# A change to a kernel

A Trainium2 kernel in raw Bass. Each change is traced through the code before it is run; then its result is given, and at the end why.

## The inputs

From the reference program:

~~~python
D_MODEL = 1024
BATCH = 1
SEQ = 128
DEPTH = 2
DEC_BATCH = 1
DEC_SEQ = 512
PAST_LEN = 128
GRID_W = 64
HEAD_DIM = 64
N_HEADS = D_MODEL // HEAD_DIM
H_RET = N_HEADS // 2
H_NA = N_HEADS - H_RET
RET_DK = HEAD_DIM
RET_DV = HEAD_DIM
RET_CHUNK = 128
WIN_R = 8
WIN_C = 16
NA_QB = 16
NA_KBW = NA_QB + WIN_C
NA_NCB = GRID_W // NA_QB
MLA_HEADS = N_HEADS
MLA_Q_LORA = 384
MLA_KV_LORA = 256
MLA_NOPE = 64
MLA_ROPE = 32
MLA_V = 64
MLA_SCALE = (MLA_NOPE + MLA_ROPE) ** -0.5
ROPE_BASE = 10000.0
D_FF = 4 * D_MODEL
Q_BLOCK = 128
N_A_LAYERS = (DEPTH + 1) // 2
N_C_LAYERS = DEPTH // 2
EPS = 1e-6
NEG_INF = -1e30
AC_IN = 2 * H_RET * RET_DK + 2 * H_RET * RET_DV + 3 * H_NA * HEAD_DIM
AC_OUT = H_RET * RET_DV + H_NA * HEAD_DIM
C_IN = MLA_Q_LORA + MLA_KV_LORA + MLA_ROPE
kernel_name = 'hybrid_retention_na_mla_flow_step'
~~~

The reference program's inputs, by name, type and shape:

~~~text
x_prompt: float32 [1, 128, 1024]
x_sample: float32 [1, 512, 1024]
state_ret_fwd: float32 [1, 1, 8, 64, 64]
state_ret_bwd: float32 [1, 1, 8, 64, 64]
cache_na_k: float32 [1, 1, 8, 128, 64]
cache_na_v: float32 [1, 1, 8, 128, 64]
cache_mla_ckv: float32 [1, 1, 128, 256]
cache_mla_kpe: float32 [1, 1, 128, 32]
c: float32 [1, 1024]
c_ctx: float32 [1024]
w_ada: float32 [2, 1024, 6144]
b_ada: float32 [2, 6144]
norm_gains: float32 [2, 4, 1024]
w_mlp_in: float32 [2, 1024, 4096]
w_mlp_out: float32 [2, 4096, 1024]
w_in_ac: float32 [1, 1024, 3584]
w_out_ac: float32 [1, 1024, 1024]
ret_decay_fwd: float32 [1, 8]
ret_decay_bwd: float32 [1, 8]
na_rpb: float32 [1, 8, 15, 31]
w_in_c: float32 [1, 1024, 672]
mla_q_norm: float32 [1, 384]
mla_kv_norm: float32 [1, 256]
w_uq: float32 [1, 384, 1536]
w_uk: float32 [1, 256, 1024]
w_uv: float32 [1, 256, 1024]
w_out_c: float32 [1, 1024, 1024]
~~~

## The kernel

This version passes the check below. Parts that the changes do not touch are left out, as marked.

~~~python
from contextlib import ExitStack
import concourse.bass as bass
from concourse import mybir
F32 = mybir.dt.float32
F32R = mybir.dt.float32r
ALU = mybir.AluOpType
ACT = mybir.ActivationFunctionType
AX = mybir.AxisListType
P = 128
D = 1024
KD = D // P
TL, TC = 512, 128
T = TL + TC
NP = 128
HALF = T // 2
ROWS, GRID_W = 8, 64
BLK = P // ROWS
NB = TL // P
HD = 64
NH = 8
NH_MLA = 16
KW = 32
NKEY = KW * ROWS
RPB_R, RPB_C = 15, 31
KQ, KKV = 3, 2
ROPE = 32
# ... lines 27 to 30 left out
MLA_SCALE = 96 ** -0.5
# ... lines 32 to 34 left out
PIECE = 1024
SHIFT1, SCALE1, GATE1, SHIFT2, SCALE2, GATE2 = range(6)
A1, G1, A2, G2 = range(4)
ROW_GAIN, ROW_C, ROW_CTX, ROW_QN, ROW_KVN, VROWS = 0, 64, 72, 80, 83, 85
NORMS = (("in0", KD), ("y0a", KD), ("in0m", KD), ("y0m", KD), ("in1", KD), ("cq", KQ), ("ckv", KKV),
         ("y1a", KD), ("in1m", KD), ("y1m", KD))
PIECES = (("ac", 20), ("rv", 4), ("nv", 4), ("out0", 8), ("mlp0", 16 * NCH), ("in_c", 6),
          ("uq", 8), ("uk", 2), ("uv", 2), ("out1", 8), ("mlp1", 16 * NCH))
UNITS = (("ac", 20, "a"), ("out0", 8, "d"), ("mlp0", 16 * NCH, None), ("in_c", 6, "a"), ("uq", 16, "ad"),
# ... lines 44 to 65 left out
PIECE_AT = first_of(PIECES)
UNIT_AT = first_of(UNITS)
EVAC = evacuations()
MOD_NO = {"in0": 0, "in0m": 1, "in1": 2, "in1m": 3}
N_NA = NH * (NB + 1)
N_MLA = NH_MLA * (NB + 1)
ADA_W = 256
N_ADA = 2 * 6 * D // ADA_W
ADA_RING = 3
# ... lines 75 to 81 stand in the diff
    top = ExitStack()
    with top:
        def sem(name):
            return top.enter_context(nc.semaphore(name))
        def sb(name, shape, dt=F32, stack=top):
            return stack.enter_context(nc.sbuf_tensor(name, shape, dt))
        def lay(offset, *rows):
            with ExitStack() as s:
                if offset:
                    sb(f"pad{len(pads)}", [P, offset * 256], stack=s)
                    pads.append(offset)
                return [sb(name, shape, dt, s) for name, shape, dt in rows]
        pads = []
        ps = top.enter_context(nc.psum_tensor("ps", [P, 8, 512], F32))
# ... lines 96 to 101 left out
        ident = sb("ident", [P, P])
        ones = sb("ones", [P, P])
        gnb = sb("gnb", [P, P])
        vecT = sb("vecT", [P, VROWS])
        badaT = sb("badaT", [P, 2, 48])
        mod = sb("mod", [P, 2, 48, 2])
        coef = sb("coef", [P, 2, 4, KD, 2])
        csil, cexp = sb("csil", [P, KD, 2]), sb("cexp", [P, 16])
        dec, lg, kpos, kdec = sb("dec", [P, 16]), sb("lg", [P, 8, 16]), sb("kpos", [P, 2]), sb("kdec", [P, 2, NH])
# ... lines 111 to 116 stand in the diff
        w_hi = sb("w_hi", [P, 2, PIECE], F32R)
        w_lo = sb("w_lo", [P, 2, PIECE], F32R)
        xtok, vrow, brow = lay(0, ("xtok", [P, 5, D], F32), ("vrow", [VROWS, P], F32), ("brow", [96, P], F32))
        ada_a, modrow_a = lay(64, ("ada_a", [P, ADA_RING, KD, ADA_W], F32), ("modrow_a", [2, 2, ADA_W], F32))
        ada_b, modrow_b = lay(44, ("ada_b", [P, ADA_RING, KD, ADA_W], F32), ("modrow_b", [2, 2, ADA_W], F32))
        ada_c, modrow_c = lay(112, ("ada_c", [P, ADA_RING, KD, ADA_W], F32), ("modrow_c", [2, 2, ADA_W], F32))
        ada_d, modrow_d = lay(100, ("ada_d", [P, ADA_RING, KD, ADA_W], F32), ("modrow_d", [2, 2, ADA_W], F32))
        oT, kzn, kz, rv, gate, nv, hA_hi, hA_lo = lay(
# ... lines 125 to 151 stand in the diff
        const_in, rows_in, x_in = sem("const_in"), sem("rows_in"), sem("x_in")
        ada_in = [sem(f"ada_in{n}") for n in range(ADA_RING)]
        decay_in, dist_in = sem("decay_in"), sem("dist_in")
        w_in = [sem(f"w_in{n}") for n in range(STAGE)]
        ret_in, na_in, na_bias_in, mla_in = sem("ret_in"), sem("na_in"), sem("na_bias_in"), sem("mla_in")
        stored = sem("stored")
        w_hi_done, w_lo_done = sem("w_hi_done"), sem("w_lo_done")
        unit_done, act_evac, dve_evac = sem("unit_done"), sem("act_evac"), sem("dve_evac")
# ... lines 160 to 165 left out
        v_done, v_out = sem("v_done"), sem("v_out")
# ... lines 167 to 170 left out
        g_exp, g_done, gn_mm, gn_cen, gn_sq, gn_var, gn_root, gn_done = [
            sem(n) for n in ("g_exp", "g_done", "gn_mm", "gn_cen", "gn_sq", "gn_var", "gn_root", "gn_done")]
        bias_zero, bm_done, past_t, past_out, nk_t, nk_out, nvs_done = [
            sem(n) for n in ("bias_zero", "bm_done", "past_t", "past_out", "nk_t", "nk_out", "nvs_done")]
# ... lines 175 to 178 left out
        cn_full, cn_hi, cn_lo = sem("cn_full"), sem("cn_hi"), sem("cn_lo")
        pc_t, pc_out, tok_t, tok_out, kmas_done, km_rope, qrope_done, vm_done, vm_out, km_zero, ctx_rope = [
            sem(n) for n in ("pc_t", "pc_out", "tok_t", "tok_out", "kmas_done", "km_rope", "qrope_done", "vm_done",
# ... lines 182 to 185 left out
        class Chain:
            def __init__(self, engine, name):
                self.engine, self.sem, self.n, self.at = engine, sem(name), 0, 0
            def link(self, instruction):
                self.n += 1
                instruction.then_inc(self.sem, 1)
                self.engine.wait_ge(self.sem, self.at + self.n)
        w_ac = i["w_in_ac"][0].rearrange("(k p) m -> p k m", p=P)
        mats = {
# ... lines 195 to 205 left out
        def piece_source(name, j):
# ... lines 207 to 211 left out
                return w_ac[:, 2 * j:2 * j + 2, c:c + 512]
            if name == "in_c":
                return mats[name][:, :, P * j:min(P * (j + 1), 704)]
# ... lines 215 to 221 stand in the diff
                    return mlp_in[layer][:, :, P * (CH * c + j):P * (CH * c + j + 1)]
                return mlp_out[layer][:, CH * c:CH * (c + 1), P * (j - CH):P * (j - CH + 1)]
            return mats[name][:, :, P * j:P * (j + 1)]
# ... lines 225 to 237 left out
        def piece_used(n):
            name = [x for x, k in PIECES if PIECE_AT[x] <= n][-1]
            j = n - PIECE_AT[name]
# ... lines 241 to 249 stand in the diff
        def act_split(act, n, at=0):
            if isinstance(at, int) and n + at >= PIECE_AT["end"]:
                return
            width = piece_width(n)
            act.wait_ge(w_in[n % STAGE], 16 * (n // STAGE + 1) + at * (16 // STAGE))
            if n >= 2:
                used, count = piece_used(n - 2)
                act.wait_ge(used, count + at)
            nc.scalar.activation(w_hi[:, n % 2, 0:width], stage[:, n % STAGE, 0:width], ACT.Copy)\
                .then_inc(w_hi_done, 1)
        def dve_split(dve, n, at=0):
            if isinstance(at, int) and n + at >= PIECE_AT["end"]:
                return
            width = piece_width(n)
            dve.wait_ge(w_hi_done, n + 1 + at)
            nc.vector.tensor_tensor(w_lo[:, n % 2, 0:width], stage[:, n % STAGE, 0:width],
                                    w_hi[:, n % 2, 0:width].bitcast(F32), ALU.subtract).then_inc(w_lo_done, 1)
# ... lines 267 to 278 left out
        o_hi = [x[:, 0:T] for x in o_tiles]
        o_lo = [x[:, T:2 * T] for x in o_tiles]
# ... lines 281 to 289 stand in the diff
        def _(sp):
            def load_piece(name, j):
                n = PIECE_AT[name] + j
                src = piece_source(name, j)
                if n >= STAGE:
                    sp.wait_ge(w_lo_done, n - STAGE + 1)
                dst = stage[:, n % STAGE, 0:piece_width(n)].rearrange("p (k m) -> p k m", k=src.shape[1])
                sp.dma_start(dst, src).then_inc(w_in[n % STAGE], 16)
            def load_pieces(name):
                for j in range(dict(PIECES)[name]):
                    load_piece(name, j)
            def load_mlp(layer):
                first = PIECE_AT[f"mlp{layer}"]
                with sp.Fori(0, NCH) as c:
                    for j in range(2 * CH):
                        n = first + j
                        sp.wait_ge(w_lo_done, n - STAGE + 1 + c * (2 * CH))
# ... lines 307 to 312 left out
            sp.dma_start(ident[:], i["c_ident"]).then_inc(const_in, 16)
# ... lines 314 to 327 left out
            sp.dma_start(xtok[:, NB, :], i["x_prompt"][0]).then_inc(x_in, 16)
            sp.dma_start(kpos[:], i["c_kpos"]).then_inc(decay_in, 16)
            sp.dma_start(dec[:, 0:8], i["ret_decay_fwd"].to_broadcast([P, NH])).then_inc(decay_in, 16)
            sp.dma_start(dec[:, 8:16], i["ret_decay_bwd"].to_broadcast([P, NH])).then_inc(decay_in, 16)
# ... lines 332 to 342 left out
            sp.wait_ge(v_done, 8)
            sp.dma_start(tpos[:], i["c_tpos"]).then_inc(ret_in, 16)
            sp.dma_start(state[0:64], i["state_ret_fwd"][0, 0].rearrange("h k v -> k h v")).then_inc(ret_in, 16)
# ... lines 346 to 351 stand in the diff
            sp.wait_ge(stored, 32)
            sp.wait_ge(ret_out, NH)
# ... lines 354 to 366 stand in the diff
            sp.dma_start(o["new_na_k"][0, 0].rearrange("h t d -> t h d"), nkt[:]).then_inc(stored, 16)
            for j in range(STAGE, 8):
                load_piece("out0", j)
# ... lines 370 to 372 left out
            sp.wait_ge(unit_done, UNIT_AT["in_c"])
            sp.wait_ge(ada_done, ADA_AT["out1"])
            sp.dma_start(pastc[:, 0:256], i["cache_mla_ckv"][0, 0]).then_inc(mla_in, 16)
            sp.dma_start(pastc[:, 256:288], i["cache_mla_kpe"][0, 0]).then_inc(mla_in, 16)
# ... lines 377 to 387 stand in the diff
            for g in range(2):
                sp.wait_ge(y_out, 4 * g + 4)
                cols = slice(512 * g, 512 * (g + 1))
                for r in range(ROWS):
                    dst = o["y_sample"][0, r * GRID_W:(r + 1) * GRID_W, cols].rearrange("(b c) d -> c b d", b=NB)
                    sp.dma_start(dst, ytok[r:P:ROWS, 0:NB, cols]).then_inc(stored, 16)
                sp.dma_start(o["y_prompt"][0, :, cols], ytok[:, NB, cols]).then_inc(stored, 16)
            sp.wait_ge(stored, 16 * 24)
        @block.tensor
        def _(pe):
            mm = nc.tensor.matmul
            def free_pair(g, at=0):
                if g >= 2:
                    a, d = EVAC[g - 2]
                    if a:
                        pe.wait_ge(act_evac, a + at)
                    if d:
                        pe.wait_ge(dve_evac, d + at)
            def unit(g, n, k_tiles, m, x_hi, x_lo, at=0, half_at=0, ready=None, base=0, wide=None):
                wide = wide or m
                pe.wait_ge(w_lo_done, n + 1 + at)
# ... lines 409 to 435 left out
            def spread_root(name):
                no = NORM_NO[name]
                pe.wait_ge(rs_ready, no + 1)
                for b in range(5):
                    last = mm(spread(name)[:, P * b:P * (b + 1)], rs[:, no % 2, b:b + 1].to_broadcast([P, P]),
                              ident[:], start=True, stop=True)
                last.then_inc(rstd_done, 1)
# ... lines 443 to 501 left out
            for part in range(2):
# ... lines 503 to 506 left out
                for j in range(4):
                    n = PIECE_AT["rv"] + 4 * part + j
                    pe.wait_ge(w_lo_done, n + 1)
                    for b in range(5):
                        for kk in range(2):
                            k = 2 * j + kk
                            xh, xl = [x[:, k, P * b:P * (b + 1)] for x in (hA_hi, hA_lo)]
                            wh, wl = [w[:, n % 2, 512 * kk:512 * (kk + 1)] for w in (w_hi, w_lo)]
# ... lines 515 to 658 left out
            def mlp(layer):
                g0, n0 = UNIT_AT[f"mlp{layer}"], PIECE_AT[f"mlp{layer}"]
# ... lines 661 to 676 left out
            g0, n0 = UNIT_AT["in_c"], PIECE_AT["in_c"]
# ... lines 678 to 680 left out
            nc.tensor.transpose(ps[0:ROPE, 7, 0:P], pastc[:, 256:288], ident[:]).then_inc(pc_t, 1)
            for j in range(6):
                unit(g0 + j, n0 + j, KD, P if j < 5 else 64, hM_hi, hM_lo, ready=h_ready("in1") if j == 0 else None)
                if j == 3:
                    pe.wait_ge(pc_out, 1)
                    sum_squares("cq")
# ... lines 687 to 710 stand in the diff
                        mm(out, wl, xh, start=k == 0, stop=False)
# ... lines 712 to 725 stand in the diff
                    mm(out, xl, wh, start=False, stop=False)
                    last = mm(out, xh, wh, start=False, stop=k == KKV - 1)
# ... lines 728 to 733 stand in the diff
                if b < NB:
                    for s in range(2):
                        last = mm(ps[:, 2 * (t % 2) + s, 0:HALF], q, km[:, h, HALF * s:HALF * (s + 1)],
# ... lines 737 to 748 left out
            def mla_values(t):
# ... lines 750 to 754 left out
                for j, kt in enumerate(tiles):
                    last = mm(ps[0:HD, 6 + t % 2, 0:P], vm[:, kt, HD * h:HD * (h + 1)],
                              pTM[:, t % 2, P * j:P * (j + 1)], start=j == 0, stop=j == len(tiles) - 1)
# ... lines 758 to 764 stand in the diff
                    mla_scores(t)
                if 2 <= t < N_MLA + 2:
# ... lines 767 to 774 left out
            pe.wait_ge(dve_evac, EVAC[-1][1])
# ... lines 776 to 784 left out
        def _(act):
# ... lines 786 to 828 left out
            def mod_rows(n):
# ... lines 830 to 833 left out
                f(modrow[:, n % 2, :], ps[0:2, n % 2, 0:ADA_W], ACT.Copy).then_inc(modrow_done, 1)
            act.wait_ge(rows_out, 1)
            f(cexp[:], vecT[:, ROW_C:ROW_C + 16], ACT.Exp, scale=-1.0).then_inc(c_exp, 1)
# ... lines 837 to 850 left out
            for j in range(20):
                act_split(act, j + 1)
                act.wait_ge(unit_done, j + 1)
# ... lines 854 to 861 left out
                elif kind == 3:
                    last = f(two(oT[:, 4 + m, :]), src, ACT.Copy, scale=HD ** -0.5)
                else:
# ... lines 865 to 870 stand in the diff
                    act.wait_ge(decay_arg, 1)
                    f(lg[:, 2, :], lg[:, 1, :], ACT.Ln).then_inc(decay_exp, 1)
                    act.wait_ge(decay_arg, 2)
                    f(kdec[:], kdec[:], ACT.Exp).then_inc(decay_exp, 1)
# ... lines 875 to 878 left out
            def ret_copy(h):
# ... lines 880 to 882 left out
                f(oT[rows, h // 2, TL:T], ps[0:64, 7, 0:P], ACT.Copy).then_inc(ret_out, 1)
            for h in range(NH):
# ... lines 885 to 891 left out
                f(dmat[:, h % 2, :], dmat[:, h % 2, :], ACT.Exp).then_inc(d_exp, 1)
# ... lines 893 to 895 left out
            for h in range(NH):
                act.wait_ge(fin_done, h + 1)
                f(fin[:, h, :], ps[:, 2 + h % 2, 0:HD], ACT.Copy).then_inc(fin_out, 1)
            act.wait_ge(kd_done, NH)
# ... lines 900 to 910 stand in the diff
                s = gn_step(n)
                if s is None:
                    continue
                if s % 2 == 0:
                    act.wait_ge(gn_cen, s // 2 + 1)
                    f(sq[:, 0, :], nt[:, 0, :], ACT.Square).then_inc(gn_sq, 1)
# ... lines 917 to 919 left out
            for m in range(4):
                act.wait_ge(past_t, m + 1)
                f(kzn[0:64, 2 * m, T:T + NP], ps[0:64, m, 0:P], ACT.Copy)
                f(kzn[64:P, 2 * m + 1, T:T + NP], ps[64:P, m, 0:P], ACT.Copy).then_inc(past_out, 1)
            for h in range(NH):
                act.wait_ge(nk_t, h + 1)
                c = HD * (h % 2)
                f(nkt[:, h, :], ps[:, 4 + h % 4, c:c + HD], ACT.Copy).then_inc(nk_out, 1)
            def na_exp(t):
# ... lines 929 to 933 left out
                f(pA[:, e, 0:w], s32[:, t % 2, 0:w], ACT.Exp, bias=smA[:, 1, e:e + 1],
                  accum_out=smA[:, 2, e:e + 1]).then_inc(na_e, 1)
            def na_copy(t):
# ... lines 937 to 940 left out
                f(pTA[:, t % 2, 0:w], ps[:, 2 + t % 2, 0:w], ACT.Copy).then_inc(na_pt, 1)
# ... lines 942 to 946 left out
            def mlp(layer):
                g0, n0 = UNIT_AT[f"mlp{layer}"], PIECE_AT[f"mlp{layer}"]
                base = layer * NCH * CH
                def chunk(c):
                    at, half = c * (2 * CH), c * CH
                    for j in range(2 * CH):
                        act_split(act, n0 + j + 1, at)
                        if j < CH:
# ... lines 955 to 957 left out
                            f(two(r32[:, j % 2, :]), pair(g0 + j), ACT.Relu).then_inc(act_evac, 1)
                            act.wait_ge(act_evac, EVAC[g0][0] + j + half)
# ... lines 960 to 969 left out
            for k in range(KD):
                f(h2_hi[:, k, :], oT[:, k, :], ACT.Copy).then_inc(o_hi_done, 1)
# ... lines 972 to 984 left out
            for k in range(KKV):
                f(ckn[:, k, TL:TL + NP], ps[:, 6, P * k:P * (k + 1)], ACT.Copy)
            act.wait_ge(km_zero, 1)
            f(kmas[96:P, TL:TL + NP], ps[0:ROPE, 7, 0:P], ACT.Copy).then_inc(pc_out, 1)
# ... lines 989 to 994 stand in the diff
                if j < 5:
                    act.wait_ge(act_evac, EVAC[g][0])
                    square("cq" if j < KQ else "ckv", j % KQ, cT[:, j, :])
# ... lines 998 to 1010 stand in the diff
                if h % 2 == 0:
                    act_split(act, PIECE_AT["uq"] + h // 2 + 1)
                act.wait_ge(unit_done, g + 1)
                if h == 0:
# ... lines 1015 to 1023 stand in the diff
            act.wait_ge(qrope_done, NH_MLA)
# ... lines 1025 to 1036 stand in the diff
                act.wait_ge(m_max, t + 1)
                if t >= 3:
                    act.wait_ge(m_t, t - 2)
# ... lines 1040 to 1046 left out
            def mla_copy(t):
                act.wait_ge(m_t, t + 1)
                if t >= 2:
                    act.wait_ge(m_pv, t - 1)
                w = T if t % 5 < NB else TC
                src = ps[:, 4:6, :].rearrange("p n c -> p (n c)")
# ... lines 1053 to 1058 stand in the diff
                if t < N_MLA:
                    mla_exp(t)
                if t >= 2:
# ... lines 1062 to 1077 left out
            for k in range(KD):
                act.wait_ge(y_t, k + 1)
                src = ps[:, 2 * (k % 2):2 * (k % 2) + 2, :].rearrange("p n c -> p (n c)")[:, 0:T]
                f(ytok[:, :, P * k:P * (k + 1)], src.rearrange("p (b f) -> p b f", b=5), ACT.Copy).then_inc(y_out, 1)
        @block.vector
        def _(dve):
            chain = Chain(dve, "dve_chain")
            link = chain.link
            tt, ts, stt = nc.vector.tensor_tensor, nc.vector.tensor_scalar, nc.vector.scalar_tensor_tensor
# ... lines 1087 to 1090 left out
            def spread_ready(name):
                dve.wait_ge(rstd_done, NORM_NO[name] + 1)
                return spread(name)
# ... lines 1094 to 1119 left out
            def mod_columns(n):
# ... lines 1121 to 1128 left out
                if c % 4 == 3 and which is not None:
                    dve.wait_ge(mod_out, n + 1)
                    part = c // 4
                    for g in range(2):
                        gain = vecT[:, ROW_GAIN + 32 * layer + 8 * which:ROW_GAIN + 32 * layer + 8 * which + 8]
# ... lines 1134 to 1169 left out
            ts(w, w, 1e-30, None, ALU.max).then_inc(decay_arg, 1)
# ... lines 1171 to 1186 left out
            for s_ in range(2):
                last = ts(kdec[:, s_, :], out[:, 8 * s_:8 * s_ + 8], kpos[:, s_:s_ + 1], None, ALU.mult)
            last.then_inc(decay_arg, 1)
            back = lg[:, 0, 0:8]
# ... lines 1191 to 1196 stand in the diff
                    for n in range(25, 29):
                        dve_split(dve, n)
                dve.wait_ge(v_done, 4 * part + 4)
# ... lines 1200 to 1208 left out
            for h in range(NH):
# ... lines 1210 to 1224 left out
                for kt in range(5):
                    dve.wait_ge(rs_done, 5 * h + kt + 1)
                    if kt < NB:
                        c = ROWS * (48 - BLK * kt)
                        tt(sd[:, kt, :], ps[:, kt, :], dmat[:, h % 2, c:c + TL], ALU.mult).then_inc(sd_done, 1)
                    else:
                        tt(sd[:, 4, 0:P], ps[:, 6, 0:P], dmat[:, h % 2, 896:1024], ALU.mult).then_inc(sd_done, 1)
            dve.wait_ge(decay_exp, 3)
            for h in range(NH):
# ... lines 1234 to 1237 left out
                for s_ in range(2):
                    last = ts(kd[:, h % 2, HD * s_:HD * (s_ + 1)], ps[:, h % 2, c:c + HD], kdec[:, s_, h:h + 1], None,
                              ALU.mult)
                last.then_inc(kd_done, 1)
# ... lines 1242 to 1253 stand in the diff
                m = s // 2
                if s % 2 == 0:
                    if m:
                        dve.wait_ge(gn_done, m)
                    else:
                        dve.wait_ge(g_done, 4)
                    dve.wait_ge(gn_mm, 2 * m + 1)
                    tt(two(nt[:, 0, :]), two(oT[:, m, :]), ps[:, 4:6, 0:HALF], ALU.subtract).then_inc(gn_cen, 1)
                else:
                    dve.wait_ge(gn_mm, 2 * m + 2)
                    ts(two(rstd[:]), ps[:, 6:8, 0:HALF], EPS, None, ALU.add).then_inc(gn_var, 1)
# ... lines 1265 to 1267 left out
                    tt(oT[:, m, :], nt[:, 0, :], gate[:, m, :], ALU.mult).then_inc(gn_done, 1)
# ... lines 1269 to 1274 left out
            def na_rowmax(t):
# ... lines 1276 to 1278 left out
                if t % 10 < 8:
                    dve.wait_ge(bm_done, n + 1)
                    add = bm[:, n % 2, :]
                else:
                    add = bm[:, 0, NKEY:NKEY + NP]
# ... lines 1284 to 1314 left out
            def mlp(layer):
                g0, n0 = UNIT_AT[f"mlp{layer}"], PIECE_AT[f"mlp{layer}"]
                base = layer * NCH * CH
                dve.wait_ge(y_zero, layer + 1)
                def chunk(c):
                    at, half = c * (2 * CH), c * CH
                    for j in range(2 * CH):
# ... lines 1322 to 1330 left out
                        else:
                            dve.wait_ge(unit_done, g0 + j + 1 + at)
                            y = two(yT[:, j - CH, :])
                            tt(y, y, pair(g0 + j), ALU.add).then_inc(dve_evac, 1)
# ... lines 1335 to 1354 left out
            for k in range(KQ):
                if k >= 2:
                    dve.wait_ge(cn_lo, k - 1)
                link(tt(nt[:, k % 2, :], cT[:, k, :], rstd_q, ALU.mult))
# ... lines 1359 to 1379 stand in the diff
                    dve.wait_ge(qrope_done, h)
                for s_, (a, b) in enumerate(((0, HALF), (HALF, TL))):
# ... lines 1382 to 1385 left out
                dve.wait_ge(dve_evac, EVAC[g][1])
                tt(qm[64:96, h, 0:TL], rt[64:96, 0, :], rt[64:96, 1, :], ALU.add).then_inc(qrope_done, 1)
            dve_split(dve, PIECE_AT["uk"] + 1)
            dve_split(dve, PIECE_AT["uv"])
            dve_split(dve, PIECE_AT["uv"] + 1)
            for j in range(12):
# ... lines 1392 to 1398 stand in the diff
                dve.wait_ge(m_s, t + 1)
                if t >= 2:
# ... lines 1401 to 1404 left out
            def mla_norm(t):
# ... lines 1406 to 1408 left out
                ts(pM[:, e, 0:w], pM[:, e, 0:w], smM[:, 2, e:e + 1], None, ALU.mult).then_inc(m_p, 1)
            def mla_store(t):
# ... lines 1411 to 1413 left out
                nc.vector.tensor_copy(qm[rows, h, P * b:P * (b + 1)], ps[0:64, 6 + t % 2, 0:P]).then_inc(m_out, 1)
# ... lines 1415 to 1427 left out
        def _(pool):
# ... lines 1429 to 1433 left out
            nc.gpsimd.memset(gnb[0:64, 0:64], 1.0 / HD).then_inc(filled, 1)
            nc.gpsimd.memset(gnb[64:P, 64:P], 1.0 / HD).then_inc(filled, 1)
# ... lines 1436 to 1439 left out
            def add_squares(name):
                for k in range(1, NORM_K[name] - 1):
# ... lines 1442 to 1444 left out
                    sub(rstd[:], rstd[:], sq[:, k % 2, :], ALU.add).then_inc(added, 1)
            add_squares("in0")
            def low_parts(name, hi, lo):
                for k in range(KD):
# ... lines 1449 to 1459 stand in the diff
                m, b, h = n // 8, n % 8 // 2, 2 * (n // 8) + n % 2
                if n >= 2:
                    pool.wait_ge(na_max, 10 * ((n - 2) // 8) + (n - 2) % 8 + 1)
                u = (16, 8, 8, 0)[b]
                sub(bm[:, n % 2, 0:NKEY].rearrange("p (c r) -> p c r", r=ROWS),
                    bias[:, h, :, u:u + KW].rearrange("p r c -> p c r"),
                    mask[:, b, :].rearrange("p (c r) -> p c r", r=ROWS), ALU.add).then_inc(bm_done, 1)
# ... lines 1467 to 1479 left out
            nc.gpsimd.memset(kmas[64:P, :], 0.0).then_inc(km_zero, 1)
            pool.wait_ge(km_zero, 1)
            add_squares("cq")
            for k in range(KQ):
                pool.wait_ge(cn_hi, k + 1)
                sub(cq_lo[:, k, :], nt[:, k % 2, :], cq_hi[:, k, :].bitcast(F32), ALU.subtract).then_inc(cn_lo, 1)
            for k in range(KKV):
                pool.wait_ge(cn_hi, KQ + k + 1)
                sub(ck_lo[:, k, :], ckn[:, k, :], ck_hi[:, k, :].bitcast(F32), ALU.subtract).then_inc(cn_lo, 1)
            pool.wait_ge(cn_lo, KQ + KKV)
# ... lines 1490 to 1520 left out
def shape_constants():
# ... lines 1522 to 1531 left out
    tpos = np.broadcast_to(np.stack([time + 1, TL - time]), (P, 2, TL)).astype(np.float32)
    kpos = np.stack([P - 1 - part, part], axis=1).astype(np.float32)
    mask = np.zeros((P, NB, KW, ROWS), np.float32)
# ... lines 1535 to 1547 left out
    rope = np.concatenate([cos, sin, cos * MLA_SCALE, sin * MLA_SCALE]).astype(np.float32)
# ... lines 1549 to 1571 left out
~~~

## The check

Each version is built for the chip and then run in the instruction-level simulator with its race detector on. The run must end, and the outputs must be finite and agree with the reference within bounds. A version can fail by a data race, a semaphore race, a deadlock, NaN or inf, wrong values, a read of memory that it has not written, or a refusal by the build. The simulator fills memory that was never written with NaN and refuses most reads of bytes that still belong to an earlier tile.

## Change 1, to the kernel above

~~~diff
--- before.py
+++ after.py
@@ -75,7 +75,8 @@
 ADA_PARTS = (("start", 13), ("group", 14), ("out0", 7), ("mlp0", 7), ("out1", 7))
 ADA_AT = first_of(ADA_PARTS)
 ADA_SPLIT = ADA_AT["group"]
-GN_FIRST = 4
+GN_FIRST = 1
+GATE_AT = (12, 14, 16, 18)
 FIRST_KEY = (0, 64, 192, 256)
 SPAN = ((0, TL), (TL, T))
 def build(nc, i, o):
@@ -111,6 +112,7 @@
         rstd = sb("rstd", [P, T])
         rs = sb("rs", [P, 2, 5])
         eps = sb("eps", [P, 1])
+        smM = sb("smM", [P, 3, 3])
         sq = sb("sq", [P, 2, T])
         nt = sb("nt", [P, 2, T])
         stage = sb("stage", [P, STAGE, PIECE])
@@ -125,27 +127,29 @@
             0, ("oT", [P, KD, T], F32), ("kzn", [P, NH, T + NP], F32), ("kz", [P, NH, T], F32),
             ("rv", [P, 5, 512], F32), ("gate", [P, 4, T], F32), ("nv", [P, 5, 512], F32),
             ("hA_hi", [P, KD, T], F32R), ("hA_lo", [P, KD, T], F32R))
-        dmat, tpos, edec, qE, sd, state, kd, fin = lay(
-            94, ("dmat", [P, 2, 1024], F32), ("tpos", [P, 2, TL], F32),
-            ("edec", [P, 2, TL], F32), ("qE", [P, 2, TL], F32), ("sd", [P, 5, 512], F32),
+        dmat, tpos, sd, state, kd, fin = lay(
+            94, ("dmat", [P, 2, 1024], F32), ("tpos", [P, 2, TL], F32), ("sd", [P, 5, 512], F32),
             ("state", [P, NH, HD], F32), ("kd", [P, 2, P], F32), ("fin", [P, NH, HD], F32))
+        edec, qE = sq[:, :, 0:TL], nt[:, :, 0:TL]
         [dist] = lay(134, ("dist", [P, 1024], F32))
-        bias, mask, bm, kpast, vpast, s32, pA, pTA, smA, nkt, nvs = lay(
-            94, ("bias", [P, NH, ROWS, 48], F32), ("mask", [P, NB, NKEY], F32), ("bm", [P, 2, NKEY + NP], F32),
-            ("kpast", [P, NH, HD], F32), ("vpast", [P, NH, HD], F32), ("s32", [P, 2, 384], F32),
+        mask, bm, kpast, vpast, pA, pTA, smA, nkt, nvs = lay(
+            94, ("mask", [P, NB, NKEY], F32), ("bm", [P, 2, NKEY + NP], F32),
+            ("kpast", [P, NH, HD], F32), ("vpast", [P, NH, HD], F32),
             ("pA", [P, 3, 384], F32), ("pTA", [P, 2, 384], F32), ("smA", [P, 4, 3], F32),
             ("nkt", [P, NH, HD], F32), ("nvs", [P, 3, 512], F32))
+        [bias] = lay(121, ("bias", [P, NH, ROWS, 48], F32))
+        s32 = sq[:, :, 0:384]
         hM_hi, hM_lo, h2_hi, h2_lo, yT, r32, s2 = lay(
             0, ("hM_hi", [P, KD, T], F32R), ("hM_lo", [P, KD, T], F32R), ("h2_hi", [P, CH, T], F32R),
             ("h2_lo", [P, CH, T], F32R), ("yT", [P, KD, T], F32), ("r32", [P, 2, T], F32), ("s2", [P, 2, T], F32))
-        qm, km, vm, ck_hi, ck_lo, kmas, rope, ckn = lay(
+        qm, km, vm, ck_hi, ck_lo, rope, kmas, ckn = lay(
             0, ("qm", [P, NH_MLA, T], F32), ("km", [P, NH_MLA, T + NP], F32), ("vm", [P, 6, D], F32),
-            ("ck_hi", [P, KKV, T + NP], F32R), ("ck_lo", [P, KKV, T + NP], F32R), ("kmas", [P, T + NP], F32),
-            ("rope", [P, TL], F32), ("ckn", [P, KKV, T + NP], F32))
+            ("ck_hi", [P, KKV, T + NP], F32R), ("ck_lo", [P, KKV, T + NP], F32R), ("rope", [P, TL], F32),
+            ("kmas", [P, T + NP], F32), ("ckn", [P, KKV, T + NP], F32))
         [cT] = lay(40, ("cT", [P, 6, T], F32))
         pastc, tokc, rt = lay(60, ("pastc", [P, 288], F32), ("tokc", [P, 288], F32), ("rt", [P, 2, TL], F32))
         cq_hi, cq_lo = lay(88, ("cq_hi", [P, KQ, T], F32R), ("cq_lo", [P, KQ, T], F32R))
-        pM, pTM, smM = lay(112, ("pM", [P, 3, T], F32), ("pTM", [P, 2, T], F32), ("smM", [P, 3, 3], F32))
+        pM, pTM = lay(112, ("pM", [P, 3, T], F32), ("pTM", [P, 2, T], F32))
         [o6] = lay(40, ("o6", [P, 6, 2 * (T + NP)], F32R))
         [o2] = lay(126, ("o2", [P, 2, 2 * T], F32R))
         [ytok] = lay(0, ("ytok", [P, 5, D], F32))
@@ -215,7 +219,7 @@
             if name == "uq":
                 return mats[name][:, :, 2 * P * j:2 * P * (j + 1)]
             if name in ("uk", "uv"):
-                return mats[name][:, j:j + 1, :]
+                return mats[name][:, :, 512 * j:512 * (j + 1)]
             if name.startswith("mlp"):
                 layer, c, j = int(name[3]), j // 16, j % 16
                 if j < CH:
@@ -241,9 +245,9 @@
             if name in ("rv", "nv"):
                 return v_done, j + 1 + 4 * (name == "nv")
             if name == "uv":
-                return vm_done, 12
+                return vm_done, 6 * (j + 1)
             if name == "uk":
-                return unit_done, UNIT_AT["uk"] + 8
+                return unit_done, UNIT_AT["uk"] + 4 * (j + 1)
             if name == "uq":
                 return unit_done, UNIT_AT["uq"] + 2 * j + 2
             return unit_done, UNIT_AT[name] + j + 1
@@ -281,9 +285,6 @@
         def gn_step(n):
             s = n - ADA_SPLIT - GN_FIRST
             return s if 0 <= s < 8 else None
-        def gate_step(n):
-            m = n - ADA_SPLIT
-            return m if m < 4 else None
         block = top.enter_context(nc.Block())
         grid = lambda x: x.rearrange("(r c) d -> c r d", c=GRID_W)
         @block.sync
@@ -346,6 +347,13 @@
             sp.dma_start(state[64:P], i["state_ret_bwd"][0, 0].rearrange("h k v -> k h v")).then_inc(ret_in, 16)
             for j in range(STAGE):
                 load_piece("out0", j)
+            sp.wait_ge(bias_zero, 1)
+            rpb = i["na_rpb"]
+            for c in range(BLK):
+                for r in range(ROWS):
+                    q = ROWS * c + r
+                    sp.dma_start(bias[q:q + 1, :, :, c + 1:c + 1 + RPB_C],
+                                 rpb[0:1, :, ROWS - 1 - r:2 * ROWS - 1 - r, :]).then_inc(na_bias_in, 16)
             sp.wait_ge(fin_out, NH)
             sp.dma_start(o["new_ret_fwd"][0, 0].rearrange("h k v -> k h v"), fin[0:64]).then_inc(stored, 16)
             sp.dma_start(o["new_ret_bwd"][0, 0].rearrange("h k v -> k h v"), fin[64:P]).then_inc(stored, 16)
@@ -354,13 +362,6 @@
             sp.dma_start(mask[:], i["c_mask"]).then_inc(na_in, 16)
             sp.dma_start(kpast[:], i["cache_na_k"][0, 0].rearrange("h t d -> t h d")).then_inc(na_in, 16)
             sp.dma_start(vpast[:], i["cache_na_v"][0, 0].rearrange("h t d -> t h d")).then_inc(na_in, 16)
-            sp.wait_ge(bias_zero, 1)
-            rpb = i["na_rpb"]
-            for c in range(BLK):
-                for r in range(ROWS):
-                    q = ROWS * c + r
-                    sp.dma_start(bias[q:q + 1, :, :, c + 1:c + 1 + RPB_C],
-                                 rpb[0:1, :, ROWS - 1 - r:2 * ROWS - 1 - r, :]).then_inc(na_bias_in, 16)
             sp.dma_start(o["new_na_v"][0, 0].rearrange("h t d -> t h d"),
                          nv[:, NB, :].rearrange("p (h d) -> p h d", h=NH)).then_inc(stored, 16)
             sp.wait_ge(nk_out, NH)
@@ -377,11 +378,14 @@
             sp.dma_start(rope[:], i["c_rope"]).then_inc(mla_in, 16)
             for j in range(STAGE, 6):
                 load_piece("in_c", j)
-            load_pieces("uq")
-            load_pieces("uk")
+            for j in range(6):
+                load_piece("uq", j)
             sp.wait_ge(tok_out, 1)
             sp.dma_start(o["new_mla_ckv"][0, 0], tokc[:, 0:256]).then_inc(stored, 16)
             sp.dma_start(o["new_mla_kpe"][0, 0], tokc[:, 256:288]).then_inc(stored, 16)
+            for j in range(6, 8):
+                load_piece("uq", j)
+            load_pieces("uk")
             load_pieces("uv")
             load_pieces("out1")
             load_mlp(1)
@@ -687,24 +691,26 @@
                 if j == 4:
                     spread_root("cq")
             sum_squares("ckv")
-            spread_root("ckv")
             g0, n0 = UNIT_AT["uq"], PIECE_AT["uq"]
             for h in range(NH_MLA):
                 ready = (lambda k: pe.wait_ge(cn_lo, k + 1)) if h == 0 else None
                 unit(g0 + h, n0 + h // 2, KQ, P, cq_hi, cq_lo, ready=ready, base=P * (h % 2), wide=2 * P)
-            pe.wait_ge(cn_lo, KQ + KKV)
-            pe.wait_ge(pc_out, 1)
-            for k in range(KKV):
-                nc.tensor.transpose(ps[:, 6, P * k:P * (k + 1)], ckn[:, k, TL + NP:T + NP], ident[:])
-            nc.tensor.transpose(ps[:, 7, 0:ROPE], cT[0:ROPE, 5, TL:T], ident[0:ROPE, 0:ROPE]).then_inc(tok_t, 1)
-            pe.wait_ge(tok_out, 1)
+                if h == 1:
+                    spread_root("ckv")
+                if h == 6:
+                    pe.wait_ge(cn_lo, KQ + KKV)
+                    for k in range(KKV):
+                        nc.tensor.transpose(ps[:, 6, P * k:P * (k + 1)], ckn[:, k, TL + NP:T + NP], ident[:])
+                    nc.tensor.transpose(ps[:, 7, 0:ROPE], cT[0:ROPE, 5, TL:T], ident[0:ROPE, 0:ROPE])\
+                        .then_inc(tok_t, 1)
             g0, n0 = UNIT_AT["uk"], PIECE_AT["uk"]
-            pe.wait_ge(w_lo_done, n0 + 2)
             for m in range(8):
-                g = g0 + m
+                g, n = g0 + m, n0 + m // 4
+                pe.wait_ge(w_lo_done, n + 1)
                 free_pair(g)
                 for k in range(KKV):
-                    wh, wl = [w[:, (n0 + k) % 2, P * m:P * (m + 1)] for w in (w_hi, w_lo)]
+                    c = 512 * k + P * (m % 4)
+                    wh, wl = [w[:, n % 2, c:c + P] for w in (w_hi, w_lo)]
                     for s in range(2):
                         out = ps[:, 2 * (g % 2) + s, 0:384]
                         xh, xl = [x[:, k, 384 * s:384 * (s + 1)] for x in (ck_hi, ck_lo)]
@@ -712,14 +718,15 @@
                         mm(out, wh, xl, start=False, stop=False)
                         last = mm(out, wh, xh, start=False, stop=k == KKV - 1)
                 last.then_inc(unit_done, 1)
-            n0 = PIECE_AT["uv"]
-            pe.wait_ge(w_lo_done, n0 + 2)
+            pe.wait_ge(tok_out, 1)
             for j in range(12):
-                b, s = j // 2, j % 2
+                s, b = j // 6, j % 6
+                n = PIECE_AT["uv"] + s
+                pe.wait_ge(w_lo_done, n + 1)
                 if j >= 4:
                     pe.wait_ge(vm_out, j - 3)
                 for k in range(KKV):
-                    wh, wl = [w[:, (n0 + k) % 2, 512 * s:512 * (s + 1)] for w in (w_hi, w_lo)]
+                    wh, wl = [w[:, n % 2, 512 * k:512 * (k + 1)] for w in (w_hi, w_lo)]
                     xh, xl = [x[:, k, P * b:P * (b + 1)] for x in (ck_hi, ck_lo)]
                     out = ps[:, 4 + j % 4, :]
                     mm(out, xh, wl, start=k == 0, stop=False)
@@ -728,6 +735,8 @@
                 last.then_inc(vm_done, 1)
             def mla_scores(t):
                 h, b = t // 5, t % 5
+                if b == 0:
+                    pe.wait_ge(kmas_done, h + 1)
                 if t >= 2:
                     pe.wait_ge(m_e, t - 1)
                 q = qm[:, h, P * b:P * (b + 1)]
@@ -758,7 +767,6 @@
                 last.then_inc(m_pv, 1)
             pe.wait_ge(act_evac, EVAC[UNIT_AT["uk"] + 7][0])
             pe.wait_ge(vm_out, 12)
-            pe.wait_ge(kmas_done, NH_MLA)
             pe.wait_ge(ctx_rope, 1)
             for t in range(N_MLA + 3):
                 if t < N_MLA:
@@ -865,6 +873,12 @@
                     f(two(kzn[0:64, 2 * m, 0:T]), pair(j, slice(0, 64)), ACT.Copy)
                     last = f(two(kzn[64:P, 2 * m + 1, 0:T]), pair(j, slice(64, P)), ACT.Copy)
                 last.then_inc(act_evac, 1)
+                if j in GATE_AT:
+                    m = GATE_AT.index(j)
+                    act.wait_ge(act_evac, EVAC[8 + m][0])
+                    if m >= 2:
+                        act.wait_ge(g_done, m - 1)
+                    f(nt[:, m % 2, :], gate[:, m, :], ACT.Exp, scale=-1.0).then_inc(g_exp, 1)
                 if j == 8:
                     act.wait_ge(decay_in, 16 * 3)
                     f(lg[:, 0, :], dec[:], ACT.Exp, scale=LN2).then_inc(decay_exp, 1)
@@ -900,11 +914,6 @@
             for n in range(ADA_SPLIT, ADA_SPLIT + ADA_RING):
                 load_ada(nc.scalar, n)
             for n in range(ADA_SPLIT, ADA_AT["out0"]):
-                m = gate_step(n)
-                if m is not None:
-                    if m >= 2:
-                        act.wait_ge(g_done, m - 1)
-                    f(nt[:, m % 2, :], gate[:, m, :], ACT.Exp, scale=-1.0).then_inc(g_exp, 1)
                 mod_rows(n)
                 if n + ADA_RING < ADA_AT["out0"]:
                     load_ada(nc.scalar, n + ADA_RING)
@@ -989,6 +998,10 @@
             for j in range(6):
                 g, n = UNIT_AT["in_c"] + j, PIECE_AT["in_c"] + j
                 act_split(act, n + 1)
+                if j == 5:
+                    for k in range(KQ):
+                        act.wait_ge(cn_full, k + 1)
+                        f(cq_hi[:, k, :], nt[:, k % 2, :], ACT.Copy).then_inc(cn_hi, 1)
                 act.wait_ge(unit_done, g + 1)
                 m = P if j < 5 else 64
                 f(two(cT[0:m, j, :]), pair(g, slice(0, m)), ACT.Copy).then_inc(act_evac, 1)
@@ -998,13 +1011,7 @@
                 if j == KQ:
                     square_root("cq", KQ * P)
             square_root("ckv", KKV * P)
-            for k in range(KQ):
-                act.wait_ge(cn_full, k + 1)
-                f(cq_hi[:, k, :], nt[:, k % 2, :], ACT.Copy).then_inc(cn_hi, 1)
-            act.wait_ge(pc_out, 1)
-            for k in range(KKV):
-                act.wait_ge(cn_full, KQ + k + 1)
-                f(ck_hi[:, k, :], ckn[:, k, :], ACT.Copy).then_inc(cn_hi, 1)
+            act.wait_ge(act_evac, EVAC[UNIT_AT["in_c"] + 5][0])
             f(kmas[96:P, TL + NP:T + NP], cT[0:ROPE, 5, TL:T], ACT.Copy).then_inc(km_rope, 1)
             for h in range(NH_MLA):
                 g = UNIT_AT["uq"] + h
@@ -1015,9 +1022,15 @@
                     act.wait_ge(cn_lo, KQ)
                 f(two(qm[0:64, h, :]), pair(g, slice(0, 64)), ACT.Copy, scale=MLA_SCALE)
                 f(two(qm[96:P, h, :]), pair(g, slice(64, 96)), ACT.Copy, scale=MLA_SCALE).then_inc(act_evac, 1)
-            act.wait_ge(tok_t, 1)
-            f(tokc[:, 0:256], ps[:, 6, 0:256], ACT.Copy)
-            f(tokc[:, 256:288], ps[:, 7, 0:ROPE], ACT.Copy).then_inc(tok_out, 1)
+                if h == 1:
+                    act.wait_ge(pc_out, 1)
+                    for k in range(KKV):
+                        act.wait_ge(cn_full, KQ + k + 1)
+                        f(ck_hi[:, k, :], ckn[:, k, :], ACT.Copy).then_inc(cn_hi, 1)
+                if h == 7:
+                    act.wait_ge(tok_t, 1)
+                    f(tokc[:, 0:256], ps[:, 6, 0:256], ACT.Copy)
+                    f(tokc[:, 256:288], ps[:, 7, 0:ROPE], ACT.Copy).then_inc(tok_out, 1)
             act_split(act, PIECE_AT["uk"] + 1)
             act.wait_ge(tok_out, 1)
             act.wait_ge(stored, 16 * 6)
@@ -1025,12 +1038,13 @@
             act.wait_ge(km_rope, 2)
             for m in range(8):
                 g = UNIT_AT["uk"] + m
+                if m == 4:
+                    act_split(act, PIECE_AT["uv"])
                 act.wait_ge(unit_done, g + 1)
                 for s in range(2):
                     src = ps[64 * s:64 * s + 64, 2 * (g % 2):2 * (g % 2) + 2, 0:384]
                     last = f(km[0:64, 2 * m + s, :].rearrange("p (n c) -> p n c", n=2), src, ACT.Copy)
                 last.then_inc(act_evac, 1)
-            act_split(act, PIECE_AT["uv"])
             act_split(act, PIECE_AT["uv"] + 1)
             act.wait_ge(vm_done, 12)
             def mla_exp(t):
@@ -1053,6 +1067,8 @@
                 f(pTM[:, t % 2, 0:w], src[:, 0:w], ACT.Copy).then_inc(m_pt, 1)
             def head_high(h):
                 act.wait_ge(m_out, 5 * (h + 1))
+                if h == 12:
+                    act.wait_ge(kmas_done, NH_MLA)
                 rows = slice(64 * (h % 2), 64 * (h % 2) + 64)
                 f(o_hi[h // 2][rows], qm[rows, h, :], ACT.Copy).then_inc(o_hi_done, 1)
             for t in range(N_MLA + 2):
@@ -1191,6 +1207,12 @@
             link(ts(back, out[:, 8:16], -1.0, None, ALU.mult))
             for n in range(10, 24):
                 dve_split(dve, n)
+                if n - 2 in GATE_AT:
+                    m = GATE_AT.index(n - 2)
+                    dve.wait_ge(g_exp, m + 1)
+                    link(ts(nt[:, m % 2, :], nt[:, m % 2, :], 1.0, None, ALU.add))
+                    link(nc.vector.reciprocal(nt[:, m % 2, :], nt[:, m % 2, :]))
+                    tt(gate[:, m, :], gate[:, m, :], nt[:, m % 2, :], ALU.mult).then_inc(g_done, 1)
             dve_split(dve, 24)
             for part in range(2):
                 if part:
@@ -1242,12 +1264,6 @@
             for n in range(ADA_SPLIT, ADA_AT["out0"]):
                 if n > ADA_SPLIT:
                     mod_columns(n - 1)
-                m = gate_step(n)
-                if m is not None:
-                    dve.wait_ge(g_exp, m + 1)
-                    link(ts(nt[:, m % 2, :], nt[:, m % 2, :], 1.0, None, ALU.add))
-                    link(nc.vector.reciprocal(nt[:, m % 2, :], nt[:, m % 2, :]))
-                    tt(gate[:, m, :], gate[:, m, :], nt[:, m % 2, :], ALU.mult).then_inc(g_done, 1)
                 s = gn_step(n)
                 if s is None:
                     continue
@@ -1359,21 +1375,25 @@
                 ts(nt[:, k % 2, :], nt[:, k % 2, :], vecT[:, ROW_QN + k:ROW_QN + k + 1], None, ALU.mult)\
                     .then_inc(cn_full, 1)
             root("ckv")
-            rstd_kv = spread_ready("ckv")
-            dve.wait_ge(cn_lo, KQ)
-            dve.wait_ge(pc_out, 1)
-            for k in range(KKV):
-                link(tt(nt[:, k, :], cT[:, KQ + k, :], rstd_kv, ALU.mult))
-                gain = vecT[:, ROW_KVN + k:ROW_KVN + k + 1]
-                ts(ckn[:, k, 0:TL], nt[:, k, 0:TL], gain, None, ALU.mult)
-                ts(ckn[:, k, TL + NP:T + NP], nt[:, k, TL:T], gain, None, ALU.mult).then_inc(cn_full, 1)
-            dve.wait_ge(act_evac, EVAC[UNIT_AT["in_c"] + 5][0])
-            tt(rt[0:ROPE, 0, :], cT[0:ROPE, 5, 0:TL], rope[0:ROPE, :], ALU.mult)
-            link(tt(rt[0:ROPE, 1, :], cT[ROPE:64, 5, 0:TL], rope[ROPE:64, :], ALU.mult))
-            tt(kmas[64:96, 0:TL], rt[0:ROPE, 0, :], rt[0:ROPE, 1, :], ALU.add).then_inc(km_rope, 1)
+            dve_split(dve, PIECE_AT["uq"] + 1)
+            def key_latents():
+                rstd_kv = spread_ready("ckv")
+                dve.wait_ge(cn_lo, KQ)
+                dve.wait_ge(pc_out, 1)
+                for k in range(KKV):
+                    link(tt(nt[:, k, :], cT[:, KQ + k, :], rstd_kv, ALU.mult))
+                    gain = vecT[:, ROW_KVN + k:ROW_KVN + k + 1]
+                    ts(ckn[:, k, 0:TL], nt[:, k, 0:TL], gain, None, ALU.mult)
+                    ts(ckn[:, k, TL + NP:T + NP], nt[:, k, TL:T], gain, None, ALU.mult).then_inc(cn_full, 1)
+                dve.wait_ge(act_evac, EVAC[UNIT_AT["in_c"] + 5][0])
+                tt(rt[0:ROPE, 0, :], cT[0:ROPE, 5, 0:TL], rope[0:ROPE, :], ALU.mult)
+                link(tt(rt[0:ROPE, 1, :], cT[ROPE:64, 5, 0:TL], rope[ROPE:64, :], ALU.mult))
+                tt(kmas[64:96, 0:TL], rt[0:ROPE, 0, :], rt[0:ROPE, 1, :], ALU.add).then_inc(km_rope, 1)
             for h in range(NH_MLA):
                 g = UNIT_AT["uq"] + h
-                if h % 2 == 0:
+                if h == 2:
+                    key_latents()
+                if h and h % 2 == 0:
                     dve_split(dve, PIECE_AT["uq"] + h // 2 + 1)
                 dve.wait_ge(act_evac, EVAC[g][0])
                 if h:
@@ -1392,7 +1412,7 @@
                 dve.wait_ge(vm_done, j + 1)
                 if j == 0:
                     dve.wait_ge(unit_done, UNIT_AT["uq"] + NH_MLA)
-                nc.vector.tensor_copy(vm[:, j // 2, 512 * (j % 2):512 * (j % 2 + 1)], ps[:, 4 + j % 4, :])\
+                nc.vector.tensor_copy(vm[:, j % 6, 512 * (j // 6):512 * (j // 6 + 1)], ps[:, 4 + j % 4, :])\
                     .then_inc(vm_out, 1)
             def mla_rowmax(t):
                 e, b2 = t % 3, 2 * (t % 2)
@@ -1449,11 +1469,13 @@
                     pool.wait_ge(h_hi_done, KD * MOD_NO[name] + k + 1)
                     sub(lo[:, k, :], nt[:, k % 2, :], hi[:, k, :].bitcast(F32), ALU.subtract).then_inc(h_lo_done, 1)
             low_parts("in0", hA_hi, hA_lo)
+            pool.wait_ge(v_done, 8)
+            nc.gpsimd.memset(bias[:], 0.0).then_inc(bias_zero, 1)
             pool.wait_ge(stored, 32)
             pool.wait_ge(ret_out, NH)
             pool.wait_ge(fin_out, NH)
-            nc.gpsimd.memset(bm[:], 0.0)
-            nc.gpsimd.memset(bias[:], 0.0).then_inc(bias_zero, 1)
+            nc.gpsimd.memset(bm[:], 0.0).then_inc(bias_zero, 1)
+            pool.wait_ge(bias_zero, 2)
             pool.wait_ge(na_in, 16 * 3)
             pool.wait_ge(na_bias_in, 16 * BLK * ROWS)
             for n in range(8 * 4):
~~~

### Trace

1. Hunks in order.
- GN_FIRST 4→1; GATE_AT is added.
- smM (36 bytes per partition) moves to the top level.
- edec and qE become views of sq and nt; s32 becomes a view of sq. bias gets its own offset 121; the NA buffers at 94 shift down. rope and kmas swap places.
- uk and uv pieces are cut by columns, not by k; piece_used follows.
- gate_step goes. SP loads bias earlier and stores tokc between uq pieces 5 and 6.
- PE: spread_root("ckv") after h=1, token transposes after h=6 (banks 6, 7), uk/uv reindexed, kmas_done waited on per head.
- ACT: gate Exp in the ac loop, cq_hi at j=5, ck_hi at h=1, tokc at h=7, uv split at m=4, a wait in head_high(12).
- DVE: gates at n=14, 16, 18, 20; key_latents at h=2; vm indices.
- Pool: bias memset after v_done 8, bm memset second, a wait on bias_zero 2.

2. Layout at 94, in KiB per partition. dmat 94–102, tpos –106, sd –116, state –118, kd –119, fin –121. bias is 8·8·48·4 = 12 KiB: 121–133. dist is 134–138. Does bias meet live retention data? It ends below dist and starts exactly where fin ends. It does overlap hA_lo (114–134). Pool runs `pool.wait_ge(v_done, 8)` before the memset, the ac, rv and nv matmuls are the readers of hA, and the Trainium skill's TensorE page says matmuls complete in program order. Closed.

3. NA buffers: mask 94–98, bm –101, kpast –103, vpast –105, pA –109.5, pTA –112.5, smA 48 bytes, nkt to about 114.55, nvs to about 120.55. They stay below bias. mask, kpast and vpast are loaded after `sp.wait_ge(stored, 32)` and `ret_out`; stored 32 follows fin_out NH, which follows all kd work and so all sd products on DVE. bm is cleared after the same waits on Pool. Those are covered.

4. nvs is different: 114.55–120.55 now lies over fin (119–121), which two SP stores read. Before, nvs was at about 129.5–135.5, beyond fin at 127–129. Is the nvs write ordered after stored 32? The line that writes nvs is left out. ACT's nkt copies stand behind past_t, and kpast comes after stored 32, so an nvs write behind that chain would be safe; one directly after the GN loop would need its own wait. This cannot be decided on the printed lines and stays a residual risk.

5. Semaphore bias_zero: the bias memset makes 1, SP waits 1; bm makes 2, Pool waits 2, then na_in 48 and na_bias_in 16·128. Can the bm increment meet SP's wait? bm waits for fin_out and stored 32. SP issues the fin stores only after passing bias_zero 1, so bm's increment follows. Closed.

6. Gates. Units 8..11 write gate; at j=12, m=0, ACT waits EVAC[8] and writes nt[0]. nt's earlier readers (hA parts) are done, since PE's units consumed hA_lo. DVE at n=14: split 14 needs w_hi_done 15, made by ACT at j=13 after the exp at j=12; then g_exp 1. At j=16 ACT waits g_done 1, given after n=14; PE's unit 16 needs from DVE only w_lo of n=16, which DVE gives before its gate step at that trip. At j=18 it waits g_done 2, given after n=16. Last: n=20, g_exp 4 from j=18, while split 20 is at j=19. There is no cycle.

7. edec and qE in sq and nt: does GN overwrite them early? DVE writes nt only after `gn_mm`, which PE issues behind the retention matmuls reading qE; ACT squares into sq after gn_cen, behind DVE's edec reads. s32[0] follows gn_mm 8 on DVE, behind PE's read of the squares. Slices 0:512 and 0:384 fit 640.

8. GN at n = SPLIT+1..SPLIT+8 of 14 trips; all eight steps run. Every printed engine uses gn_step, so they move alike. PE's wait for oT is left out.

9. In_c, j=5: ACT waits cn_full before evacuating unit 5. Does cn_full need that evacuation? It needs rstd for "cq": square_root at j=3, spread_root after PE's unit 4. The split of uq 0 precedes the wait. For k=2 DVE wants cn_lo 1, from cn_hi 1, which ACT gives within its loop. No cycle.

10. Uq. DVE splits uq+1 before h=0, handles h=0 and 1, then key_latents: rstd_done comes from PE after unit 1; it emits cn_full 4 and 5. ACT after h=1 waits exactly those, then at h=2 splits uq+2, which DVE awaits after key_latents. PE unit 2 needs w_lo of uq+1, already given. PE after h=6 waits cn_lo 5, from Pool. That also puts DVE's reads of the spread before the writes to banks 6 and 7, and ACT's cT evacuation before cn_hi. ACT at h=7 gets tok_t. Pieces needed by then reach uq+4, and SP has loaded 0..5 before its tok_out wait. Closed.

11. The old `pe.wait_ge(tok_out, 1)` now stands before uv, the first later user of banks 6 and 7 (4+j%4); uk uses banks 0–3. km over tokc, cT and rt: ACT waits stored 96, the sixth store, plus qrope_done 16 and km_rope 2.

12. Uk index: piece m//4, column 512k+128(m%4); m=0→0, m=5→piece 1 at 128, m=7→384. Splits: uv waits unit_done uk+4 at m=4, when units 0–3 are evacuated; uv+1 waits uk+8. Uv: j=0→s 0, b 0; j=7→s 1, b 1; vm[:, j%6, 512(j//6)] agrees. vm_done 6 and 12 match piece_used. Width 2·512 = 1024 fits the stage.

13. Attention memory: ck 112–124, rope 124–126, kmas 126–129, ckn –135. pM 112–119.5 and pTM –124.5 touch ck and rope only; ACT holds vm_done 12 and qrope_done 16. kmas stays live now, so smM's old place at 124.5 is no longer in question. o2 at 126 covers kmas; its first writer is head_high(12), closed by `act.wait_ge(kmas_done, NH_MLA)`. PE waits kmas_done h+1 at each b==0; the Pool loop is left out, but the final count 16 suits one increment per head.

14. Weighing: the printed waits leave no cycle, value error or unwritten read. The riskiest access seen is o2 over kmas, covered by the wait at h == 12. The unprinted nvs write over fin is the remaining doubt; if it fails, a data race is expected first. The forecast is a pass.

Verdict before the run: it passes the check (chance of passing: 64 in 100).

### Result

The version passed the check.

## Why change 1 passed

A near version failed with a data race:

~~~text
RaceCondition: Single-core race (core 0)
READ(cT) without proper synchronization with prior op WRITE(cT) which is Activation instruction #523, but this READ is only synchronized with Activation instructions through #520.
Prior Instruction I-9597 : ACT Activation wait:S[unit_done]>=98 out=[dt.float32@cT_set+3200:[[3840, 64], [1, 640]]] in=[dt.float32@ps_set+1024:[[4096, 64], [512, 2], [1, 320]], 0, 1, 0] func=ActivationFunctionType.Copy  update:S[act_evac]++1
Current Instruction I-9601 : ACT Activation out=[dt.float32@kmas_set+74368:[[768, 32], [1, 128]]] in=[dt.float32@cT_set+3712:[[3840, 32], [1, 128]], 0, 1, 0] func=ActivationFunctionType.Copy  update:S[km_rope]++1
~~~

From that version to this one:

~~~diff
--- before.py
+++ after.py
@@ -113,4 +113,5 @@
         rs = sb("rs", [P, 2, 5])
         eps = sb("eps", [P, 1])
+        smM = sb("smM", [P, 3, 3])
         sq = sb("sq", [P, 2, T])
         nt = sb("nt", [P, 2, T])
@@ -142,12 +143,12 @@
             0, ("hM_hi", [P, KD, T], F32R), ("hM_lo", [P, KD, T], F32R), ("h2_hi", [P, CH, T], F32R),
             ("h2_lo", [P, CH, T], F32R), ("yT", [P, KD, T], F32), ("r32", [P, 2, T], F32), ("s2", [P, 2, T], F32))
-        qm, km, vm, ck_hi, ck_lo, kmas, rope, ckn = lay(
+        qm, km, vm, ck_hi, ck_lo, rope, kmas, ckn = lay(
             0, ("qm", [P, NH_MLA, T], F32), ("km", [P, NH_MLA, T + NP], F32), ("vm", [P, 6, D], F32),
-            ("ck_hi", [P, KKV, T + NP], F32R), ("ck_lo", [P, KKV, T + NP], F32R), ("kmas", [P, T + NP], F32),
-            ("rope", [P, TL], F32), ("ckn", [P, KKV, T + NP], F32))
+            ("ck_hi", [P, KKV, T + NP], F32R), ("ck_lo", [P, KKV, T + NP], F32R), ("rope", [P, TL], F32),
+            ("kmas", [P, T + NP], F32), ("ckn", [P, KKV, T + NP], F32))
         [cT] = lay(40, ("cT", [P, 6, T], F32))
         pastc, tokc, rt = lay(60, ("pastc", [P, 288], F32), ("tokc", [P, 288], F32), ("rt", [P, 2, TL], F32))
         cq_hi, cq_lo = lay(88, ("cq_hi", [P, KQ, T], F32R), ("cq_lo", [P, KQ, T], F32R))
-        pM, pTM, smM = lay(112, ("pM", [P, 3, T], F32), ("pTM", [P, 2, T], F32), ("smM", [P, 3, 3], F32))
+        pM, pTM = lay(112, ("pM", [P, 3, T], F32), ("pTM", [P, 2, T], F32))
         [o6] = lay(40, ("o6", [P, 6, 2 * (T + NP)], F32R))
         [o2] = lay(126, ("o2", [P, 2, 2 * T], F32R))
@@ -1011,4 +1012,5 @@
                     square_root("cq", KQ * P)
             square_root("ckv", KKV * P)
+            act.wait_ge(act_evac, EVAC[UNIT_AT["in_c"] + 5][0])
             f(kmas[96:P, TL + NP:T + NP], cT[0:ROPE, 5, TL:T], ACT.Copy).then_inc(km_rope, 1)
             for h in range(NH_MLA):
@@ -1066,4 +1068,6 @@
             def head_high(h):
                 act.wait_ge(m_out, 5 * (h + 1))
+                if h == 12:
+                    act.wait_ge(kmas_done, NH_MLA)
                 rows = slice(64 * (h % 2), 64 * (h % 2) + 64)
                 f(o_hi[h // 2][rows], qm[rows, h, :], ACT.Copy).then_inc(o_hi_done, 1)
~~~

The change moves the `cq_hi` copies into trip j == 5 and drops ACT's later waits on `pc_out` and `cn_full` before the km_rope copy. ACT then evacuates unit 5 into `cT[0:64, 5, :]` and, after `square_root("ckv", KKV * P)`, reads `cT[0:ROPE, 5, TL:T]` on the same engine. Trip 5 skips the `if j < 5:` wait, so program order alone would stand between write and read.

`act.wait_ge(act_evac, EVAC[UNIT_AT["in_c"] + 5][0])` closes that. The near version lacks this line and fails exactly there: I-9597 writes cT with `S[act_evac]++1`, I-9601 reads it into kmas, and the read is synchronized only through Activation #520, not #523. The deciding rule is the one behind the message: on ACT a same-engine read after write needs a wait or an explicit drain.

In the kernel before the change, ACT waited for `cn_full` 1 to 5 before this copy; its `cq_hi` copies stood behind unit 5's evacuation, and their `cn_hi` led through Pool's `cn_lo` and DVE's `cn_full` back to ACT, so that chain covered the pair.

The near version also lacks the smM move, the rope/kmas swap and the `kmas_done` wait at h == 12. By layout, smM at 124.5 KiB would meet kmas while later heads still use it; that fault is likely but not run.

On a chip. No chip run of this version is shown, and a pass in the simulator leaves that open.

The trace in hindsight. The forecast was right. Step 13 closed the kmas, smM and o2 risks with the right lines. The place where the near version broke was not examined: step 9 treats j = 5 only as a deadlock question, step 10 speaks only of cT before `cn_hi`, and step 11 names km_rope only as a count, so the added `act_evac` wait was never named. Step 10's "ACT's cT evacuation before cn_hi" holds for the ck part only, since the cq_hi increments precede unit 5's evacuation in trip 5; as it speaks of `cn_lo` 5, it stands. Step 4 rested on left-out lines for nvs over fin; the pass settles that doubt for the simulator. Steps 8 and 13 also leaned on left-out lines.

To carry over. When a change moves or removes waits between an engine's write and its own later read, look for a wait that covers that write, or an explicit drain, before the read; program order on ACT did not satisfy the race detector here.
